# A change to a kernel

A Trainium2 kernel in Tile for eight cores. Each change is traced through the code before it is run; then its result is given, and at the end why.

## The inputs

From the reference program:

~~~python
D_MODEL = 1024
BATCH = 1
SEQ = 512
DEPTH = 2
GRID_W = 64
CTX_LEN = 256
HEAD_DIM = 64
ATTN_DIM = D_MODEL // 2
N_Q_HEADS = ATTN_DIM // HEAD_DIM
N_KV_HEADS = N_Q_HEADS // 4
Q_PER_KV = N_Q_HEADS // N_KV_HEADS
KV_DIM = N_KV_HEADS * HEAD_DIM
GMLP_DIM = D_MODEL - ATTN_DIM
GMLP_GROUP_DIM = 128
N_GMLP_GROUPS = GMLP_DIM // GMLP_GROUP_DIM
CHUNK = 128
MIX_DIM = ATTN_DIM + GMLP_DIM
IN_DIM = ATTN_DIM + 2 * KV_DIM + 2 * GMLP_DIM
FF_DIM = 4 * D_MODEL
Q_BLOCK = 128
ROPE_THETA = 10000.0
EPS = 1e-6
N_MOD = 6
kernel_name = "hybrid_gmlp_gqa_prefix_dit"
_drawn_inputs = setup_float32
def setup_float32(seed: int = 0) -> dict:
    key = jax.random.key(0)
    ks = jax.random.split(key, 17)
    f32 = jnp.float32
    nrm = lambda k, shape, s: (jax.random.normal(k, shape, f32) * s)
    gain = lambda k, shape: 1.0 + 0.02 * jax.random.normal(k, shape, f32)
    return {
        "x": nrm(ks[0], (BATCH, SEQ, D_MODEL), 1.0),
        "c": nrm(ks[1], (BATCH, D_MODEL), 1.0),
        "ctx": nrm(ks[2], (BATCH, CTX_LEN, D_MODEL), 1.0),
        "c_ctx": nrm(ks[3], (D_MODEL,), 1.0),
        "w_mod": nrm(ks[4], (DEPTH, D_MODEL, N_MOD * D_MODEL), D_MODEL ** -0.5),
        "b_mod": nrm(ks[5], (DEPTH, N_MOD * D_MODEL), 0.02),
        "norm1_g": gain(ks[6], (DEPTH, D_MODEL)),
        "w_in": nrm(ks[7], (DEPTH, D_MODEL, IN_DIM), D_MODEL ** -0.5),
        "q_norm_g": gain(ks[8], (DEPTH, HEAD_DIM)),
        "k_norm_g": gain(ks[9], (DEPTH, HEAD_DIM)),
        "gmlp_norm_g": gain(ks[10], (DEPTH, GMLP_DIM)),
        "w_spatial": nrm(ks[11], (DEPTH, N_GMLP_GROUPS, CHUNK, CHUNK), CHUNK ** -0.5),
        "b_spatial": gain(ks[12], (DEPTH, N_GMLP_GROUPS, CHUNK)),
        "w_out": nrm(ks[13], (DEPTH, MIX_DIM, D_MODEL), MIX_DIM ** -0.5),
        "norm2_g": gain(ks[14], (DEPTH, D_MODEL)),
        "w_ff1": nrm(ks[15], (DEPTH, D_MODEL, FF_DIM), D_MODEL ** -0.5),
        "w_ff2": nrm(ks[16], (DEPTH, FF_DIM, D_MODEL), FF_DIM ** -0.5),
    }
def setup_float32(seed=0):
    import zlib
    import numpy as np
    out = dict(_drawn_inputs(seed))
    spreads = {}
    factors = {'ctx': 3.367,
     'norm1_g': 4.145,
     'q_norm_g': 8.0,
     'k_norm_g': 8.0,
     'gmlp_norm_g': 7.095,
     'b_spatial': 7.271,
     'norm2_g': 2.863}
    for name, (base, spread) in spreads.items():
        noise = np.random.default_rng([zlib.crc32(name.encode()), seed]).standard_normal(out[name].shape)
        drawn = base * np.exp(spread * noise) if base else spread * noise
        out[name] = __import__('jax').numpy.asarray(drawn.astype(out[name].dtype))
    for name, factor in factors.items():
        out[name] = (out[name] * factor).astype(out[name].dtype)
    return out
def setup_inputs():
    return {k: jnp.asarray(v).astype(jnp.bfloat16) for k, v in setup_float32(0).items()}
~~~

## The kernel

This version passes the check below.

~~~python
import einops
import numpy as np
import concourse.bass as bass
from concourse import mybir
BF = mybir.dt.bfloat16
F32 = mybir.dt.float32
ACTF = mybir.ActivationFunctionType
ALU = mybir.AluOpType
AX = mybir.AxisListType
ALL = ("core_a", "core_b", "hbm")
GROUPS = [list(range(8))]
EPS = 1e-6
def input_shard_spec():
    return {
        "w_ff1": (None, None, ALL),
        "w_ff2": (None, ALL, None),
        "w_spatial": (None, ("core_a", "core_b"), None, None),
        "b_spatial": (None, ("core_a", "core_b"), None),
        "gmlp_norm_g": (None, ("core_a", "core_b")),
    }
class Dyn:
    def __init__(self, size, **start):
        self.size, self.start = size, start
class Ref:
    def __init__(self, tile, chain, ids, whole=False):
        self.tile, self.chain, self.ids, self.whole = tile, chain, ids, whole
    def _next(self, step, ids, whole=False):
        return Ref(self.tile, self.chain + [step], ids, self.whole or whole)
    def __getitem__(self, key):
        keys = key if isinstance(key, tuple) else (key,)
        whole = False
        plain = []
        for k in keys:
            if isinstance(k, (slice, int)):
                plain.append(k)
            else:
                whole = True
                plain.append(slice(0, k.size))
        dyn = any(isinstance(k, Dyn) for k in keys)
        def step(a, eng):
            if not dyn:
                return a[key]
            return a[tuple(bass.ds(k.start[eng], k.size) if isinstance(k, Dyn) else k for k in keys)]
        return self._next(step, self.ids[tuple(plain)], whole)
    def rearrange(self, pattern, **kw):
        return self._next(lambda a, eng: a.rearrange(pattern, **kw), einops.rearrange(self.ids, pattern, **kw))
    def unsqueeze(self, d):
        return self._next(lambda a, eng: a.unsqueeze(d), np.expand_dims(self.ids, d))
    def broadcast_to(self, shape):
        return self._next(lambda a, eng: a.broadcast_to(shape), np.broadcast_to(self.ids, shape))
    def real(self, eng=None):
        a = self.tile.real()
        for step in self.chain:
            a = step(a, eng)
        return a
    def mask(self):
        t = self.tile
        m = np.zeros(t.free, bool)
        if self.whole:
            m[:] = True
        else:
            m[np.unique(self.ids[0]) % t.free] = True
        first, last = self.ids.reshape(self.ids.shape[0], -1)[[0, -1], 0] // t.free
        return int(first), int(last), m
    @property
    def n(self):
        return int(np.prod(self.ids.shape[1:]))
class Tile:
    def __init__(self, prog, pool, shape, dt, name, tag, bufs):
        self.pool, self.shape, self.dt, self.name, self.tag, self.bufs = pool, shape, dt, name, tag, bufs
        self.psum = pool is prog.psum
        self.free = int(np.prod(shape[1:]))
        self.ap = None
        self.writes, self.reads, self.users = [], [], 0
        self.ids = np.arange(shape[0] * self.free, dtype=np.int32).reshape(shape)
    def __getitem__(self, key):
        return Ref(self, [], self.ids)[key] if key != slice(None) else Ref(self, [lambda a, eng: a[:]], self.ids)
    def real(self):
        if self.ap is None:
            kw = dict(name=self.name)
            if self.tag:
                kw.update(tag=self.tag, bufs=self.bufs)
            self.ap = self.pool.tile(self.shape, self.dt, **kw)
        return self.ap
class Op:
    def __init__(self, eng, emit, dur, lat):
        self.eng, self.emit, self.dur, self.lat = eng, emit, dur, lat
        self.deps, self.outs, self.tiles, self.banks = {}, [], set(), ()
        self.start = self.end = None
        self.xfer = 0.0
        self.load = False
        self.release = 0.0
        self.bias = 0.0
        self.ins = None
class Engine:
    def __init__(self, prog, name, nc_engine):
        self.prog, self.name, self.e = prog, name, nc_engine
    def __getattr__(self, method):
        def call(*args, **kw):
            return self.prog.record({self.name: getattr(self.e, method)}, method, args, kw)
        return call
class Choice:
    def __init__(self, *engines):
        self.engines = engines
    def tensor_copy(self, *args):
        return self.engines[0].prog.record(
            {e.name: e.e.copy if e.name == "ACT" else e.e.tensor_copy for e in self.engines}, "tensor_copy", args, {})
    def tensor_tensor(self, *args):
        return self.engines[0].prog.record({e.name: e.e.tensor_tensor for e in self.engines}, "tensor_tensor", args, {})
class Program:
    def __init__(self, tc, psum):
        self.tc, self.psum, self.ops = tc, psum, []
        self.bias, self.window, self.filler, self.look = 0.0, 5, None, 0.02
    def tile(self, pool, shape, dt, name, tag="", bufs=1):
        return Tile(self, pool, list(shape), dt, name, tag, bufs)
    def touch(self, op, ref, write):
        t = ref.tile
        lo, hi, m = ref.mask()
        op.tiles.add(t)
        for o, l, h, mm in t.writes + (t.reads if write else []):
            if o is not op and l <= hi and lo <= h and (mm & m).any():
                op.deps[o] = True
        (t.writes if write else t.reads).append((op, lo, hi, m))
    def cost(self, eng, method, refs, outs, kw):
        n = max([r.n for r in refs] or [1])
        if method == "dma_start":
            return 0.6
        if eng == "PE":
            return max(0.027, outs[0].n / 1900)
        if eng == "DVE":
            mode = 1.0
            if not any(r.tile.psum for r in refs):
                small = all(r.tile.dt == BF for r in refs)
                if method == "tensor_tensor" and small:
                    mode = 2.0
                if method in ("tensor_copy", "tensor_scalar", "memset"):
                    mode = 4.0 if small else 2.0
            elif method == "tensor_copy" and all(r.tile.dt == BF for r in refs):
                mode = 2.0
            if method == "reciprocal":
                mode = 0.15
            columns = sum(r.n == 1 for r in refs) if method in ("tensor_scalar", "scalar_tensor_tensor") else 0
            return 0.07 + n / 960 / mode + 0.058 * columns
        if eng == "ACT":
            slow = 0.0 if any(r.tile.psum for r in refs if r not in outs) else 0.038
            return 0.055 + n / 1200 + slow + (0.09 if "accum_out" in kw or isinstance(kw.get("scale"), Ref) else 0)
        return 0.03 + n / (1150 if method in ("tensor_copy", "memset") else 390)
    def record(self, engines, method, args, kw):
        refs = [a for a in list(args) + list(kw.values()) if isinstance(a, Ref)]
        outs = [kw["out"]] if "out" in kw else [args[0]]
        outs = [o for o in outs if isinstance(o, Ref)]
        if "accum_out" in kw:
            outs.append(kw["accum_out"])
        reads = [r for r in refs if not any(r is o for o in outs)]
        alts = {e: self.cost(e, method, refs, outs, kw) for e in engines}
        eng = min(alts, key=alts.get)
        def emit():
            real = [a.real(op.eng) if isinstance(a, Ref) else a for a in args]
            rkw = {k: (a.real(op.eng) if isinstance(a, Ref) else a) for k, a in kw.items()}
            return engines[op.eng](*real, **rkw)
        op = Op(eng, emit, alts[eng], 0.2 if eng == "PE" else 0.14)
        op.alts = alts
        if eng == "PE":
            op.cols, op.rows = outs[0].n, args[1].ids.shape[0]
            op.head = outs[0].tile.last_pe.head if kw.get("start") is False else op
        for r in reads:
            self.touch(op, r, False)
        op.banks = tuple({r.tile for r in reads if r.tile.psum})
        for o in outs:
            self.touch(op, o, True)
            if eng == "PE":
                last = getattr(o.tile, "last_pe", None)
                if last is not None:
                    op.deps[last] = True
                o.tile.last_pe = op
        op.bias = self.bias
        self.ops.append(op)
        return op
    def load(self, engine, out, in_, nbytes, after=None, paced=False, release=0.0):
        op = self.record({engine.name: engine.e.dma_start}, "dma_start", (), dict(out=out, in_=in_))
        op.xfer, op.lat, op.release = nbytes / 360e3, 1.5, release
        if after is not None:
            op.deps[after] = True
            op.after = after
        op.load = paced
        return op
    def exchange(self, emit, dst, src, nbytes):
        op = Op("Pool", emit, 0.1, 1.6)
        op.alts = {"Pool": 0.1}
        op.xfer = nbytes / 360e3
        self.touch(op, src, False)
        self.touch(op, dst, True)
        op.bias = self.bias
        self.ops.append(op)
        return op
    def order(self):
        ops = self.ops
        users = {op: [] for op in ops}
        for op in ops:
            for d in op.deps:
                users[d].append(op)
            for t in op.tiles:
                t.users += 1
        tail = {}
        for op in reversed(ops):
            tail[op] = min(op.alts.values()) + op.xfer + max([op.lat + tail[u] for u in users[op]] or [0])
        for op in ops:
            if op.eng == "PE" and op.head is not op:
                tail[op] = max(tail[op], tail[op.head] + 0.01)
        left = {op: len(op.deps) for op in ops}
        slots = {}
        free_at = {}
        dma_free = 0.0
        flight = []
        ready = {e: [] for e in ("PE", "DVE", "ACT", "Pool", "SP")}
        avail = {op: op.release for op in ops}
        for op in ops:
            if not left[op]:
                for e in op.alts:
                    ready[e].append(op)
        clock = {e: 0.0 for e in ready}
        done = []
        for op in ops:
            op.tagged = [t for t in op.tiles if t.tag]
        held = {}
        turns = {}
        columns = {}
        def pe_time(start, op):
            tick = int((start * 1.012 + 9.6) / 3.4133)
            rate = 1200.0
            if columns.get(tick - 1, 0) >= 3060:
                rate = 1950.0 if columns.get(tick - 2, 0) >= 3060 else 2400.0
            columns[tick] = columns.get(tick, 0) + op.cols * op.rows / 128
            return max(0.027, op.cols / rate)
        while any(ready.values()):
            best = None
            for e, lst in ready.items():
                cand = []
                now, s0 = clock[e], 1e9
                for op in lst:
                    s = avail[op]
                    if s < now:
                        s = now
                    if s > s0:
                        continue
                    for t in op.banks:
                        if t in turns:
                            for x, end in turns[t].items():
                                if x != e and end + 0.16 > s:
                                    s = end + 0.16
                    if len(op.alts) > 1 and not all(
                            s + op.alts[e] <= max(avail[op], clock[x]) + d for x, d in op.alts.items()):
                        continue
                    for t in op.tagged:
                        if t not in slots:
                            f = free_at.setdefault(t.tag, [0.0] * t.bufs)
                            s = max(s, min(f)) if f else 1e9
                    if op.load and len(flight) >= self.window:
                        s = max(s, flight[-self.window])
                    if s <= s0:
                        cand.append((s, op))
                        s0 = min(s0, s + self.look)
                if not cand or s0 >= 1e9:
                    continue
                s, op = max((c for c in cand if c[0] <= s0), key=lambda c: tail[c[1]] + c[1].bias)
                if best is None or s < best[0]:
                    best = (s, op, e)
            assert best is not None, "no instruction can start"
            s, op, op.eng = best
            op.dur = pe_time(s, op) if op.eng == "PE" else op.alts[op.eng]
            for e in op.alts:
                ready[e].remove(op)
            for t in op.tiles:
                if t.tag and t not in slots:
                    f = free_at[t.tag]
                    f.remove(min(f))
                    slots[t] = True
            if op.eng == "PE" and self.filler and clock["PE"] > 2.0:
                while s - clock["PE"] > 0.3:
                    f = Op("PE", self.filler, 0.0, 0.0)
                    f.cols, f.rows, f.start = 512, 128, clock["PE"]
                    f.dur = pe_time(f.start, f)
                    clock["PE"] = f.end = f.start + f.dur
                    done.append(f)
            op.start = s
            clock[op.eng] = s + op.dur
            for t in op.banks:
                turns.setdefault(t, {})[op.eng] = s + op.dur
            end = s + op.dur
            if op.xfer:
                begin = max(dma_free, end + (0.7 if op.eng != "Pool" else 0.1))
                dma_free = begin + op.xfer
                end = dma_free
            fin = end + (op.lat if op.xfer else 0)
            if op.load:
                flight.append(fin)
            op.end = fin
            done.append(op)
            for t in op.tiles:
                t.users -= 1
                t_end = held[t] = max(held.get(t, 0), fin)
                if t.tag and t.users == 0:
                    free_at[t.tag].append(t_end + 0.1)
            for u in users[op]:
                lat = 0.0 if op.xfer else op.lat
                if op.eng == "PE" and "PE" in u.alts:
                    lat = 0.0
                avail[u] = max(avail[u], fin + lat)
                left[u] -= 1
                if not left[u]:
                    for e in u.alts:
                        ready[e].append(u)
        self.done = sorted(done, key=lambda o: o.start)
        return self.done
    def emit(self):
        flight = []
        for op in self.order():
            op.ins = op.emit()
            if getattr(op, "after", None) is not None:
                self.sync(op.ins, op.after.ins)
            if op.load:
                if len(flight) >= self.window:
                    self.sync(op.ins, flight[-self.window])
                flight.append(op.ins)
    def sync(self, later, earlier):
        self.tc.add_manual_dep(
            later.ins, earlier.ins.name,
            mybir.DependencyInfo(mybir.DependencyClass.Sync, mybir.DependencyReason.DATA),
            reason="load window")
def rope_table():
    t = np.arange(512)
    inv = 10000.0 ** (-np.arange(16, dtype=np.float32) / 16)
    pos = np.stack([t // 64, t % 64], axis=1).astype(np.float32)
    ang = pos[:, :, None] * inv[None, None, :]
    cos, sin = np.cos(ang), np.sin(ang)
    c = np.stack([cos, cos], axis=2).reshape(512, 64)
    s = np.stack([-sin, sin], axis=2).reshape(512, 64)
    tab = np.stack([c, s], axis=1).reshape(2, 2, 128, 2, 64)
    both = np.stack([tab, tab[:, ::-1]])
    return np.ascontiguousarray(both.transpose(0, 3, 1, 2, 4, 5)).astype(np.float32)
def kernel(tc, ins, outs):
    nc = tc.nc
    with tc.sbuf_pool(name="const", bufs=1) as cp, tc.sbuf_pool(name="work", bufs=2) as wp, \
            tc.psum_pool(name="psB", bufs=1) as pb:
        body(tc, nc, ins, outs, cp, wp, pb)
def body(tc, nc, ins, outs, cp, wp, pb):
    prog = Program(tc, pb)
    V, S, G, T, SY = (Engine(prog, n, e) for n, e in (
        ("DVE", nc.vector), ("ACT", nc.scalar), ("Pool", nc.gpsimd), ("PE", nc.tensor), ("SP", nc.sync)))
    def ct(name, shape, dt=F32):
        return prog.tile(cp, shape, dt, name)
    def wt(tag, shape, dt=F32, bufs=2):
        return prog.tile(wp, shape, dt, tag, tag, bufs)
    VS, VG = Choice(V, S), Choice(V, G)
    def nbytes(ref):
        return ref.ids.size * (2 if ref.tile.dt == BF else 4)
    def p1(shape, dt=F32):
        return prog.tile(pb, shape, dt, "p1", "p1", 7)
    BIAS = dict(s00=-101.0, x00=-14.0, c00=-48.0, h00=10.0, h01=78.0, h02=164.0, u00=-43.0, q00=124.0, t00=38.0, g00=7.0, o00=93.0, f00=-43.0, n00=-203.0, q01=155.0, t01=195.0, g01=47.0, o01=150.0, f01=274.0, n01=135.0, q02=166.0, t02=7.0, g02=8.0, o02=-29.0, f02=-157.0, n02=-40.0, q10=12.0, t10=58.0, g10=-79.0, o10=-69.0, f10=76.0, n10=-47.0, q11=-198.0, t11=-129.0, g11=-250.0, o11=-193.0, f11=-53.0, n11=-287.0, q12=109.0, p00=-59.0, a00=-31.0, p01=127.0, a01=45.0, p02=-49.0, a02=-143.0, p10=-62.0, a10=-116.0, p11=-345.0, a11=-150.0, m00=-11.0, m10=35.0)
    def rank(stage, l, g):
        prog.bias = BIAS.get(f"{stage}{l}{g}", 0.0)
    nc.scalar.preload_act_table_set("natural_log_exp_and_others")
    ctab = nc.inline_tensor(rope_table(), name="rope_tab")
    cc_r = ct("cc_r", [16, 128], BF)
    prog.load(SY, cc_r[0:8], ins["c"][:, :].rearrange("o (k p) -> (o k) p", p=128), 4096)
    prog.load(S, cc_r[8:16], ins["c_ctx"][:].rearrange("(k p) -> k p", p=128), 4096)
    wmod = [prog.tile(cp, [128, 8, 768], BF, "wmod0", "wmod", 1)]
    pid_s = nc.sync.partition_id()
    wm = ins["w_mod"]
    def mod_src(l, col, n):
        return wm[l].rearrange("(k p) n -> p k n", p=128)[:, :, bass.ds(col + pid_s * n, n)]
    prog.load(SY, wmod[0][:, :, 0:256], mod_src(0, 0, 256), nbytes(wmod[0][:, :, 0:256]))
    x_buf = prog.tile(cp, [128, 8, 1024], BF, "x_tok", "wout", 1)
    x_tok = x_buf[0:16, 0:6, :]
    xv = ins["x"][:, :, :].rearrange("o (c s i) d -> (o s) i c d", c=4, s=8, i=16)
    cv = ins["ctx"][:, :, :].rearrange("o (c s i) d -> (o s) i c d", c=2, s=8, i=16)
    prog.load(SY, x_tok[:, 4:6, :], cv[bass.ds(pid_s, 1)].rearrange("o i c d -> (o i) c d"), nbytes(x_tok[:, 4:6, :]))
    prog.load(SY, x_tok[:, 0:4, :], xv[bass.ds(pid_s, 1)].rearrange("o i c d -> (o i) c d"), nbytes(x_tok[:, 0:4, :]))
    jg = pid_s // 2
    jk = pid_s // 4
    pid_v = nc.vector.partition_id()
    hv = (pid_v % 2) * 16
    hw = 16 - hv
    vec = ct("vec", [128, 128], BF)
    prog.load(S, vec[0:96, :], ins["b_mod"][:, :].rearrange("l (a p) -> (l a) p", p=128), nbytes(vec[0:96, :]), release=2.0)
    prog.load(S, vec[96:112, :], ins["norm1_g"][:, :].rearrange("l (a p) -> (l a) p", p=128), nbytes(vec[96:112, :]), release=2.0)
    ident = ct("ident", [128, 128], BF)
    G.memset(ident[:], 1.0)
    G.affine_select(out=ident[:], in_=ident[:], compare_op=ALU.is_equal, fill=0.0, base=0,
                    pattern=[[-1, 128]], channel_multiplier=1)
    ones = ct("ones", [128, 128], BF)
    V.memset(ones[:], 1.0 / 1024)
    zeros = ct("zeros", [128, 512], BF)
    G.memset(zeros[:], 0.0)
    idle = prog.tile(pb, [128, 512], F32, "idle")
    prog.filler = lambda: nc.tensor.matmul(idle[:].real(), ones[:].real(), zeros[:].real(), start=True, stop=True)
    rank("s", 0, 0)
    th = ct("th", [128, 16])
    pc = p1([128, 16], BF)
    T.transpose(pc[:], cc_r[:], ident[0:16, 0:16])
    cf = ct("cf", [128, 16])
    V.tensor_copy(cf[:], pc[:])
    V.tensor_scalar(th[:], cf[:], -40.0, None, ALU.max)
    S.activation(th[:], th[:], ACTF.Exp, scale=-1.0)
    S.activation(th[:], th[:], ACTF.Ln, bias=1.0)
    S.activation(th[:], th[:], ACTF.Exp, scale=-1.0)
    sc = ct("sc", [128, 2, 8], BF)
    V.tensor_tensor(sc[:].rearrange("p y k -> p (y k)"), th[:], cf[:], ALU.mult)
    prog.bias = 0.0
    win, win_u, wout = [], [], []
    wi = ins["w_in"]
    def load(dst, src, ev=None):
        prog.load(SY, dst, src, nbytes(dst), ev, paced=True)
    def load_in(l, ev=None):
        w = ct(f"win{l}", [128, 8, 384], BF)
        u = ct(f"wu{l}", [128, 8, 128], BF)
        src = wi[l].rearrange("(k p) n -> p k n", p=128)
        for i, (dst, col, n) in enumerate((
                (w[:, :, 320:384], 512 + jk * 64, 64), (w[:, :, 128:192], 640 + jk * 64, 64),
                (w[:, :, 192:320], jg * 128, 128), (w[:, :, 0:128], 1280 + jg * 128, 128),
                (u[:], 768 + jg * 128, 128))):
            prog.load(SY, dst, src[:, :, bass.ds(col, n)], 2 * nbytes(dst),
                      ev if l or i >= 3 else None, paced=l > 0)
        win.append(w); win_u.append(u)
    def load_out(l, ev=None):
        w = prog.tile(cp, [128, 8, 1024], BF, f"wout{l}", "wout", 1)
        src = ins["w_out"][l].rearrange("(k p) n -> p k n", p=128)
        for h in range(8):
            load(w[:, h:h + 1], src[:, h:h + 1], ev)
        wout.append(w)
    wf1 = [ct(f"wf1_{l}", [128, 8, 512], BF) for l in range(2)]
    wf2 = [ct(f"wf2_{l}", [128, 4, 1024], BF) for l in range(2)]
    def load_f1(l, ev=None):
        a = wf1[l]
        src = ins["w_ff1"][l].rearrange("(k p) n -> p k n", p=128)
        for h in range(4):
            load(a[:, 2 * h:2 * h + 2], src[:, 2 * h:2 * h + 2], ev)
    def load_f2(l, ev=None):
        c = wf2[l]
        src = ins["w_ff2"][l].rearrange("(k p) n -> p k n", p=128)
        for h in range(4):
            load(c[:, h:h + 1], src[:, h:h + 1], ev)
    def load_mod0(ev):
        for h in range(4):
            load(wmod[0][:, 2 * h:2 * h + 2, 256:768], mod_src(0, 2048, 512)[:, 2 * h:2 * h + 2], ev)
    def load_mod1(ev):
        w = prog.tile(cp, [128, 8, 768], BF, "wmod1", "wmod", 1)
        for h in range(4):
            load(w[:, 2 * h:2 * h + 2], mod_src(1, 0, 768)[:, 2 * h:2 * h + 2], ev)
        wmod.append(w)
    pid_a = nc.scalar.partition_id()
    hs = pid_a % 2
    own_other = (Dyn(16, DVE=hv, ACT=hs * 16), Dyn(16, DVE=hw, ACT=16 - hs * 16))
    def small(dst, src, release):
        prog.load(SY, dst, src, nbytes(dst), release=release)
    tab = ct("tab", [128, 2, 2, 2, 64])
    gq = ct("gq", [128, 2, 64], BF)
    gk = ct("gk", [128, 2, 64], BF)
    small(gq[:], ins["q_norm_g"][:, :].unsqueeze(0).broadcast_to([128, 2, 64]), 4.0)
    small(gk[:], ins["k_norm_g"][:, :].unsqueeze(0).broadcast_to([128, 2, 64]), 4.0)
    small(tab[:], ctab[bass.ds(pid_s % 2, 1)].rearrange("o p g s t d -> (o p) g s t d"), 4.0)
    wsp = ct("wsp", [128, 2, 128], BF)
    small(wsp[:], ins["w_spatial"][:, :, :, :].rearrange("l o p q -> p (l o) q"), 10.0)
    bsp = ct("bsp", [128, 2, 128], BF)
    small(bsp[:], ins["b_spatial"][:, :, :].rearrange("l o p -> o l p").broadcast_to([128, 2, 128]), 10.0)
    gng_r = ct("gng_r", [2, 128], BF)
    small(gng_r[:], ins["gmlp_norm_g"][:, :], 10.0)
    vec2 = ct("vec2", [16, 128], BF)
    small(vec2[:], ins["norm2_g"][:, :].rearrange("l (a p) -> (l a) p", p=128), 10.0)
    RM = [ct("RM0a", [128, 8, 4]), ct("RM0b", [128, 8, 8]), ct("RM1", [128, 8, 12])]
    H = [[[ct(f"H{b}_{g}_{q}", [128, 8, 128], BF) for q in range(2)] for g in range(3)] for b in range(2)]
    RX = [[ct(f"RX{l}_{g}", [128, 16, 16], BF) for g in range(3 if l == 0 else 2)] for l in range(2)]
    RF = [[ct(f"RF_{g}_{q}", [128, 8, 128], BF) for q in range(2)] for g in range(3)]
    shared = [t[:].real() for t in RM + sum(H[0] + H[1] + RF, []) + RX[0] + RX[1] + [wf1[0], wf2[0]]]
    with tc.collective(replica_groups=GROUPS, shared_outs=shared, sems=54) as cc:
        sems = iter(cc.sems)
        def send(dst, src, **kw):
            s = next(sems)
            def emit():
                d = dst.real()
                ins = cc.remote_dma_broadcast_einops(d, src.real(), remote_sem=s, **kw)
                cc.wait_inc(s, ins, acquire=[d])
            prog.exchange(emit, dst, src, nbytes(dst))
        def ag(dst, src):
            send(dst, src, repeat="R p f -> S p R f")
        def a2a(dst, src):
            send(dst, src, rearrange="R p S f -> S p R f")
        vecT = ct("vecT", [128, 128])
        gng = ct("gng", [128, 2])
        M = [ct(f"M{l}", [128, 6, 8, 2]) for l in range(2)]
        A = [ct(f"A{l}", [128, 2, 8, 2]) for l in range(2)]
        def mod_send(l, b0, b1, rm):
            n = b1 - b0
            ps = p1([128, n, 2])
            for b in range(n):
                for k in range(8):
                    T.matmul(ps[:, b, :], wmod[l][:, k, (b0 + b) * 128:(b0 + b + 1) * 128], sc[:, :, k], start=(k == 0), stop=(k == 7))
            mp = ct(f"mp{l}_{b0}", [128, 2 * n])
            ev = VS.tensor_copy(mp[:], ps[:].rearrange("p b y -> p (b y)"))
            ag(rm[:], mp[:])
            return ev
        def mod_recv(l, f0, f1, rm, norms):
            m = M[l]
            m2 = m[:].rearrange("p a k y -> p (a k) y")[:, f0:f1]
            V.tensor_tensor(m2, rm[:].rearrange("p r (b y) -> p (r b) y", y=2), vecT[:, l * 48 + f0:l * 48 + f1].unsqueeze(2).broadcast_to([128, f1 - f0, 2]), ALU.add)
            for n in norms:
                gcol = vecT[:, 96 + n * 16 + l * 8:96 + n * 16 + l * 8 + 8]
                V.scalar_tensor_tensor(A[l][:, n], m[:, 1 + 3 * n], 1.0, gcol.unsqueeze(2).broadcast_to([128, 8, 2]), ALU.add, ALU.mult)
        rank("s", 0, 0)
        load_in(0, mod_send(0, 0, 2, RM[0]))
        rank("x", 0, 0)
        X = [ct(f"X{g}", [128, 8, 32]) for g in range(3)]
        for g in (2, 0, 1):
            px = p1([128, 8, 32], BF)
            for k in range(8):
                for e in range(2):
                    T.transpose(px[:, k, e * 16:e * 16 + 16], x_tok[:, 2 * g + e, k * 128:(k + 1) * 128], ident[0:16, 0:16])
            VS.tensor_copy(X[g][:], px[:])
        pv = p1([128, 112], BF)
        T.transpose(pv[:], vec[0:112, :], ident[0:112, 0:112])
        VS.tensor_copy(vecT[:, 0:112], pv[:])
        def bk(a):
            return a.unsqueeze(2).broadcast_to(list(a.ids.shape) + [32])
        def ln_exp(dst, src, scale):
            S.activation(dst, src, ACTF.Ln, bias=EPS, scale=scale)
            S.activation(dst, dst, ACTF.Exp, scale=-0.5)
        def rstd_of(g):
            sq = wt("sq", [128, 8, 32], BF)
            S.activation(sq[:], X[g][:], ACTF.Square)
            ss = p1([128, 32])
            for k in range(8):
                T.matmul(ss[:], ones[:], sq[:, k, :], start=(k == 0), stop=(k == 7))
            rs = wt("rs", [128, 32], bufs=3)
            ln_exp(rs[:], ss[:], 1.0)
            return rs
        def norm_send(l, n, g, hb, scaled=None):
            y = 1 if g == 2 else 0
            rs = None if scaled else rstd_of(g)
            t = wt("nt", [128, 8, 32])
            if scaled is None:
                VG.tensor_tensor(t[:], X[g][:], bk(A[l][:, n, :, y]), ALU.mult)
            for q in range(2):
                k = slice(4 * q, 4 * q + 4)
                if scaled is None:
                    VG.tensor_tensor(t[:, k], t[:, k], rs[:].unsqueeze(1).broadcast_to([128, 4, 32]), ALU.mult)
                else:
                    VG.tensor_tensor(t[:, k], scaled[:, k], bk(A[l][:, n, k, y]), ALU.mult)
                hs_ = wt("hsend", [128, 4, 32], BF, bufs=4)
                ev = VG.tensor_tensor(hs_[:], t[:, k], bk(M[l][:, 3 * n, k, y]), ALU.add)
                ag(H[hb][g][q][:], hs_[:].rearrange("p k t -> p (k t)"))
            return ev
        TC, TS = [], []
        def tables(l):
            tcl = ct(f"TC{l}", [128, 3, 4, 64])
            tsl = ct(f"TS{l}", [128, 2, 4, 64])
            gs = wt("gains", [128, 2, 64])
            gw = wt("gains_sw", [128, 2, 64])
            V.tensor_scalar(gs[:, 0], gq[:, l], 0.125, None, ALU.mult)
            V.tensor_copy(gs[:, 1], gk[:, l])
            a, b = (t[:].rearrange("p e (a b f) -> p (e a) b f", a=2, b=2) for t in (gs, gw))
            for h in range(2):
                VG.tensor_copy(b[:, :, h], a[:, :, 1 - h])
            for e in range(2):
                VG.tensor_copy(tcl[:, 2, 2 * e:2 * e + 2], gs[:, e].unsqueeze(1).broadcast_to([128, 2, 64]))
            for dst, gg, t in ((tcl, gs, 0), (tsl, gw, 1)):
                for e in range(2):
                    src = tab[:, :, :, t] if e else tab[:, :, 0, t].unsqueeze(2).broadcast_to([128, 2, 2, 64])
                    G.tensor_tensor(dst[:, 0:2, 2 * e:2 * e + 2], src,
                                    gg[:, e].unsqueeze(1).unsqueeze(1).broadcast_to([128, 2, 2, 64]), ALU.mult)
            TC.append(tcl); TS.append(tsl)
        wsT = ct("wsT", [128, 2, 128], BF)
        def late_consts():
            for ll in range(2):
                pw = p1([128, 128], BF)
                T.transpose(pw[:], wsp[:, ll, :], ident[:])
                VS.tensor_copy(wsT[:, ll, :], pw[:])
            pg = p1([128, 2], BF)
            T.transpose(pg[:], gng_r[:], ident[0:2, 0:2])
            VS.tensor_copy(gng[:], pg[:])
            pg = p1([128, 16], BF)
            T.transpose(pg[:], vec2[:], ident[0:16, 0:16])
            VS.tensor_copy(vecT[:, 112:128], pg[:])
        cidx = {2: 0, 0: 2, 1: 4}
        kT, Vt, qT = [], [], []
        for l in range(2):
            k_ = ct(f"kT{l}", [65, 6, 128], BF)
            v_ = ct(f"V{l}", [128, 6, 65], BF)
            G.memset(k_[64:65], 1.0)
            G.memset(v_[:, :, 64:65], 1.0)
            kT.append(k_); Vt.append(v_)
            qT.append(ct(f"qT{l}", [65, 3, 2, 128], BF))
        MS = [[ct(f"MS{l}_{g}", [128, 2, 8, 16], BF) for g in range(3 if l == 0 else 2)] for l in range(2)]
        HPs = {}
        def repack(l, g):
            HP = wt("HP", [128, 2, 8, 128], BF, bufs=3)
            for q in range(2):
                Hg = H[0][g][q][:].rearrange("p r (k t) -> p r k t", k=4)
                for e, off in enumerate(own_other):
                    ev = VS.tensor_copy(HP[:, e, 4 * q:4 * q + 4].rearrange("p k (r t) -> p r k t", r=8), Hg[:, :, :, off])
            HPs[l, g] = HP
            return ev
        def qkv(l, g, hasq):
            HP, w = HPs[l, g], win[l]
            pz = p1([128, 6, 64])
            for e in range(2):
                for k in range(8):
                    if e == 0:
                        if hasq:
                            o, r = pz[:, 1:5], w[:, k, 128:384].rearrange("p (b d) -> p b d", d=64)
                        else:
                            o, r = pz[:, 1:5:3], w[:, k, 128:384].rearrange("p (b d) -> p b d", d=64)[:, 0:4:3]
                    else:
                        o, r = pz[:, 0:6:5], w[:, k, 128:384].rearrange("p (b d) -> p b d", d=64)[:, 0:4:3]
                    T.matmul(o, HP[:, e, k, :], r, start=(k == 0), stop=(k == 7))
            q0 = 0 if hasq else 2
            z = wt("z", [128, 4, 64])
            rs = wt("rsk", [128, 4])
            junk = wt("junk", [128, 64], BF)
            VS.tensor_copy(z[:, q0:], pz[:, 2 + q0:])
            for e in range(q0, 4):
                S.activation(junk[:], z[:, e], ACTF.Square, accum_out=rs[:, e:e + 1])
            ln_exp(rs[:, q0:], rs[:, q0:], 1.0 / 64)
            VS.tensor_copy(Vt[l][:, cidx[g]:cidx[g] + 2, 0:64], pz[:, 0:2])
            t1 = wt("t1", [128, 4, 64])
            V.tensor_tensor(t1[:, q0:], z[:, q0:], TC[l][:, g, q0:], ALU.mult)
            if g != 2:
                t2 = wt("t2", [128, 4, 64])
                zz = z[:, q0:].rearrange("p e (a b f) -> p (e a) b f", a=2, b=2)
                to = t2[:, q0:].rearrange("p e (a b f) -> p (e a) b f", a=2, b=2)
                tt = TS[l][:, g, q0:].rearrange("p e (a b f) -> p (e a) b f", a=2, b=2)
                for b in range(2):
                    VG.tensor_tensor(to[:, :, b], zz[:, :, 1 - b], tt[:, :, b], ALU.mult)
                VG.tensor_tensor(t1[:, q0:], t1[:, q0:], t2[:, q0:], ALU.add)
            qk = wt("qk", [128, 4, 64], BF)
            V.tensor_tensor(qk[:, q0:], t1[:, q0:], rs[:, q0:].unsqueeze(2).broadcast_to([128, 4 - q0, 64]), ALU.mult)
            pt = p1([64, 2, 128], BF)
            for e in (2, 3):
                T.transpose(pt[:, 3 - e, :], qk[:, e, :], ident[:])
            VS.tensor_copy(kT[l][0:64, cidx[g]:cidx[g] + 2, :], pt[:])
            if hasq:
                pt = p1([64, 2, 128], BF)
                for e in range(2):
                    T.transpose(pt[:, e, :], qk[:, e, :], ident[:])
                VS.tensor_copy(qT[l][0:64, g], pt[:])
        def gmlp(l, g):
            HP = HPs[l, g]
            pgu = p1([128, 256])
            for k in range(8):
                T.matmul(pgu[:, 0:128], HP[:, 0, k, :], win[l][:, k, 0:128], start=(k == 0), stop=(k == 7))
            for k in range(8):
                T.matmul(pgu[:, 128:256], win_u[l][:, k, :], HP[:, 0, k, :], start=(k == 0), stop=(k == 7))
            sg = wt("sg", [128, 256])
            S.activation(sg[:], pgu[:], ACTF.Square)
            V.scalar_tensor_tensor(sg[:], sg[:], 1.0 / 0.044715, pgu[:], ALU.add, ALU.mult)
            V.tensor_scalar(sg[:], sg[:], -590.0, None, ALU.max)
            S.activation(sg[:], sg[:], ACTF.Exp, scale=-2.0 * 0.7978845608028654 * 0.044715)
            S.activation(sg[:], sg[:], ACTF.Ln, bias=1.0)
            S.activation(sg[:], sg[:], ACTF.Exp, scale=-1.0)
            gu = wt("gu", [128, 2, 128])
            V.tensor_tensor(gu[:].rearrange("p a f -> p (a f)"), sg[:], pgu[:], ALU.mult)
            st = wt("st", [128, 6])
            V.bn_stats(st[:], gu[:, 0])
            mv = wt("mv", [128, 2])
            V.bn_aggr(mv[:], st[:])
            ln_exp(mv[:, 1:2], mv[:, 1:2], 1.0)
            gn = wt("gn", [128, 128], BF)
            V.tensor_scalar(gn[:], gu[:, 0], mv[:, 0:1], mv[:, 1:2], ALU.subtract, ALU.mult)
            pm = p1([128, 128])
            T.matmul(pm[:], gn[:], wsT[:, l, :], start=True, stop=True)
            tm = wt("tm", [128, 128])
            V.scalar_tensor_tensor(tm[:], pm[:], gng[:, l:l + 1], bsp[:, l, :], ALU.mult, ALU.add)
            VG.tensor_tensor(MS[l][g][:, 1], tm[:].rearrange("p (s i) -> p s i", s=8), gu[:, 1].rearrange("p (s i) -> p s i", s=8), ALU.mult)
        def attn_max(l, g):
            cut = (0, 2) if g == 2 else (0, 2, 6) if l else (0, 4, 6)
            nb = len(cut) - 1
            mx = wt("mx", [128, 2, 2], BF)
            for hd in range(2):
                for b in range(nb):
                    ps = p1([128, (cut[b + 1] - cut[b]) * 128])
                    T.matmul(ps[:], qT[l][0:64, g, hd, :], kT[l][0:64, cut[b]:cut[b + 1], :].rearrange("p c t -> p (c t)"), start=True, stop=True)
                    V.tensor_reduce(mx[:, b, hd:hd + 1], ps[:], AX.X, ALU.max, negate=True)
            if nb == 2:
                V.tensor_tensor(mx[:, 0], mx[:, 0], mx[:, 1], ALU.min)
            pr = p1([65, 2, 128], BF)
            for hd in range(2):
                T.transpose(pr[64:65, hd, :], mx[:, 0, hd:hd + 1], ident[:])
            VS.tensor_copy(qT[l][64:65, g], pr[64:65])
        def attn_out(l, g):
            nk = 2 if g == 2 else 6
            PT = wt("PT", [128, 6, 2, 128], BF)
            for b in range(0, nk, 2):
                ps = p1([128, 2, 256])
                for c in range(2):
                    T.matmul(ps[:, c, :], kT[l][:, b + c, :], qT[l][:, g].rearrange("p h t -> p (h t)"), start=True, stop=True)
                S.activation(PT[:, b:b + 2].rearrange("p c h t -> p (c h t)"), ps[:].rearrange("p c t -> p (c t)"), ACTF.Exp)
            po = p1([128, 2, 65])
            for hd in range(2):
                for c in range(nk):
                    T.matmul(po[:, hd, :], PT[:, c, hd, :], Vt[l][:, c, :], start=(c == 0), stop=(c == nk - 1))
            sm = wt("sm", [128, 2])
            V.reciprocal(sm[:], po[:, :, 64])
            o = wt("o", [128, 2, 64], BF)
            V.tensor_tensor(o[:], po[:, :, 0:64], sm[:].unsqueeze(2).broadcast_to([128, 2, 64]), ALU.mult)
            pot = p1([128, 128], BF)
            T.transpose(pot[:], o[:].rearrange("p h d -> p (h d)"), ident[:])
            VS.tensor_copy(MS[l][g][:, 0], pot[:].rearrange("p (s i) -> p s i", s=8))
        def mix_send(l, g, t):
            a2a(RX[l][g][:, 8 * t:8 * t + 8], MS[l][g][:, t])
        def outproj(l, g, t):
            y = 1 if g == 2 else 0
            rx = RX[l][g][:, 8 * t:8 * t + 8].rearrange("p (j h) i -> p j h i", h=2)
            py = p1([128, 8, 32])
            for n in range(8):
                for j in range(4):
                    T.matmul(py[:, n, :], wout[l][:, 4 * t + j, n * 128:(n + 1) * 128], rx[:, j], start=(j == 0), stop=(j == 3))
            d = wt("yt", [128, 8, 32])
            V.tensor_tensor(d[:], py[:], bk(M[l][:, 2, :, y]), ALU.mult)
            V.tensor_tensor(X[g][:], X[g][:], d[:], ALU.add)
            if t:
                return
            return norm_send(l, 1, g, 1)
        def pieces(l, g):
            return ((0, 4), (4, 6), (6, 8)) if (l, g) == (1, 1) else ((0, 4), (4, 8))
        def part(t, a, b, w=32, rows=slice(0, 128)):
            flat = t[rows].rearrange("p r f -> p (r f)") if len(t.shape) == 3 else t[rows].rearrange("p r n t -> p (r n t)")
            return flat[:, a % 4 * 8 * w:a % 4 * 8 * w + (b - a) * 8 * w].rearrange("p (r f) -> p r f", r=8)
        def ff(l, g):
            y = 1 if g == 2 else 0
            Hg = [H[1][g][q][:].rearrange("p r (k t) -> p r k t", k=4) for q in range(2)]
            h1 = wt("h1", [128, 4, 256], BF)
            for m in range(4):
                pf = p1([128, 256])
                for k in range(8):
                    T.matmul(pf[:], wf1[l][:, k, m * 128:(m + 1) * 128], Hg[k // 4][:, :, k % 4, :], start=(k == 0), stop=(k == 7))
                rl = wt("rl", [128, 256], BF)
                S.activation(rl[:], pf[:], ACTF.Relu)
                V.tensor_tensor(h1[:, m], rl[:], rl[:], ALU.mult)
            for np_ in range(4):
                if np_ % 2 == 0:
                    FS = wt("FS", [128, 8, 4, 32], BF, bufs=4)
                for ni in range(2):
                    n = np_ * 2 + ni
                    pf = p1([128, 256])
                    for k in range(4):
                        T.matmul(pf[:], wf2[l][:, k, n * 128:(n + 1) * 128], h1[:, k, :], start=(k == 0), stop=(k == 3))
                    a, b = next(p for p in pieces(l, g) if p[0] <= n < p[1])
                    o = part(FS, a, b).rearrange("p s (n t) -> p s n t", t=32)[:, :, n - a, :]
                    i = pf[:].rearrange("p (s t) -> p s t", s=8)
                    gate = M[l][:, 5, n, y:y + 1]
                    if np_ % 2 == ni:
                        S.activation(o, i, ACTF.Copy, scale=gate)
                    else:
                        V.tensor_scalar(o, i, gate, None, ALU.mult)
                for a, b in pieces(l, g):
                    if b == 2 * np_ + 2:
                        a2a(part(RF[g][a // 4], a, b), part(FS, a, b))
        def ff_sum(g, a, b):
            pr = p1([128, b - a, 32])
            src = part(RF[g][a // 4], a, b)
            for r in range(8):
                T.matmul(pr[:].rearrange("p n t -> p (n t)"), ident[:], src[:, r, :], start=(r == 0), stop=(r == 7))
            return pr
        def vector_sum(g, a, b):
            src = RF[g][a // 4][:]
            acc = wt("yt", [128, 8, 32])
            two = acc[:].rearrange("p k t -> p (k t)").rearrange("p (r f) -> p r f", r=2)
            VG.tensor_tensor(two, src[:, 0:2], src[:, 2:4], ALU.add)
            VG.tensor_tensor(two, two, src[:, 4:6], ALU.add)
            VG.tensor_tensor(two, two, src[:, 6:8], ALU.add)
            for r in range(2):
                VG.tensor_tensor(X[g][:, a:b], X[g][:, a:b], acc[:, 4 * r:4 * r + 4], ALU.add)
        SUMS = (0, 1)
        def next_norm(l, g):
            for a, b in pieces(l, g):
                if g in SUMS:
                    vector_sum(g, a, b)
                    continue
                V.tensor_tensor(X[g][:, a:b], X[g][:, a:b], ff_sum(g, a, b)[:], ALU.add)
            norm_send(l + 1, 0, g, 0)
        def room(g, a, b, r):
            t = (wf1, wf2)[g][0]
            flat = t[r].rearrange("p a f -> p (a f)")
            return flat[:, a % 4 * 1024:a % 4 * 1024 + (b - a) * 1024].rearrange("p (r f) -> p r f", r=8)
        def finish(l, g):
            ov = outs[0][:, :, :].rearrange("o (c s i) f -> o c i s f", c=4, s=8, i=16)
            xo = wt("xo", [64, 512], BF, bufs=1)
            for a, b in pieces(l, g):
                q = a // 4
                r = slice(q * 32, q * 32 + 32)
                n = b - a
                xb = wt("xb", [128, 4, 32], BF)
                V.tensor_tensor(xb[:, 0:n], X[g][:, a:b], ff_sum(g, a, b)[:], ALU.add)
                px = p1([64, n, 128], BF)
                for k in range(n):
                    T.transpose(px[r, k, :], xb[:, k, :], ident[:])
                piece = xo[r, a % 4 * 128:a % 4 * 128 + n * 128]
                VS.tensor_copy(piece, px[r].rearrange("p a f -> p (a f)"))
                ag(room(g, a, b, r), piece)
                for e in range(2):
                    prog.load(SY if e else S, ov[0, 2 * g + e, :, :, a * 128:b * 128],
                              room(g, a, b, slice(q * 32 + e * 16, q * 32 + (e + 1) * 16)), 32768 * n)
        rank("c", 0, 0)
        mod_recv(0, 0, 16, RM[0], [0])
        rank("x", 0, 0)
        scaled = {}
        for g in (2, 0, 1):
            scaled[g] = wt(("t1", "t2", "yt")[g], [128, 8, 32])
            VG.tensor_tensor(scaled[g][:], X[g][:], rstd_of(g)[:].unsqueeze(1).broadcast_to([128, 8, 32]), ALU.mult)
        for g in (2, 0, 1):
            rank("h", 0, g)
            norm_send(0, 0, g, 0, scaled[g])
        rank("u", 0, 0)
        tables(0)
        late_consts()
        def mix(l, g):
            rank("t", l, g)
            attn_max(l, g)
            rank("a", l, g)
            attn_out(l, g)
            mix_send(l, g, 0)
            rank("g", l, g)
            gmlp(l, g)
            mix_send(l, g, 1)
        for g in (2, 0, 1):
            rank("q", 0, g)
            ev = repack(0, g)
            qkv(0, g, True)
            if g == 2:
                mix(0, 2)
        prog.bias = 0.0
        load_mod0(ev)
        load_out(0, ev); load_f1(0, ev); load_f2(0, ev)
        rank("m", 0, 0)
        mod_send(0, 2, 6, RM[1])
        for g in (0, 1):
            mix(0, g)
        prog.bias = 0.0
        mod_recv(0, 16, 48, RM[1], [1])
        for g in (2, 0, 1):
            rank("o", 0, g)
            rank("p", 0, g)
            outproj(0, g, 1)
            rank("o", 0, g)
            ev = outproj(0, g, 0)
        prog.bias = 0.0
        load_mod1(ev); load_in(1, ev); load_f1(1, ev); load_f2(1, ev); load_out(1, ev)
        tables(1)
        for g in (2, 0, 1):
            rank("f", 0, g)
            ff(0, g)
        rank("m", 1, 0)
        mod_send(1, 0, 6, RM[2])
        mod_recv(1, 0, 48, RM[2], [0, 1])
        for g in (2, 0, 1):
            rank("n", 0, g)
            next_norm(0, g)
            rank("q", 1, g)
            repack(1, g)
            qkv(1, g, g != 2)
        for g in (0, 1):
            mix(1, g)
        for g in (0, 1):
            rank("o", 1, g)
            rank("p", 1, g)
            outproj(1, g, 1)
            rank("o", 1, g)
            outproj(1, g, 0)
        for g in (0, 1):
            rank("f", 1, g)
            ff(1, g)
        for g in (0, 1):
            rank("n", 1, g)
            finish(1, g)
        with tc.manual_schedule():
            prog.emit()
~~~

## The check

Each version is built for the chip and then run in the instruction-level simulator with its race detector on. The run must end, and the outputs must be finite and agree with the reference within bounds. A version can fail by a data race, a semaphore race, a deadlock, NaN or inf, wrong values, a read of memory that it has not written, or a refusal by the build. The simulator fills memory that was never written with NaN and refuses most reads of bytes that still belong to an earlier tile. Tile gives a tile its slot at its first write; tiles of one tag take their slots in the order in which the code first writes them, while other ready work may be reordered; a deadlock over slots is found when the kernel is built.

## Change 1, to the kernel above

~~~diff
--- before.py
+++ after.py
@@ -275,7 +275,7 @@
                     f = free_at[t.tag]
                     f.remove(min(f))
                     slots[t] = True
-            if op.eng == "PE" and self.filler and clock["PE"] > 2.0:
+            if op.eng == "PE" and self.filler and self.filler_needs.end is not None and clock["PE"] > max(2.0, self.filler_needs.end):
                 while s - clock["PE"] > 0.3:
                     f = Op("PE", self.filler, 0.0, 0.0)
                     f.cols, f.rows, f.start = 512, 128, clock["PE"]
@@ -356,7 +356,7 @@
         return ref.ids.size * (2 if ref.tile.dt == BF else 4)
     def p1(shape, dt=F32):
         return prog.tile(pb, shape, dt, "p1", "p1", 7)
-    BIAS = dict(s00=-101.0, x00=-14.0, c00=-48.0, h00=10.0, h01=78.0, h02=164.0, u00=-43.0, q00=124.0, t00=38.0, g00=7.0, o00=93.0, f00=-43.0, n00=-203.0, q01=155.0, t01=195.0, g01=47.0, o01=150.0, f01=274.0, n01=135.0, q02=166.0, t02=7.0, g02=8.0, o02=-29.0, f02=-157.0, n02=-40.0, q10=12.0, t10=58.0, g10=-79.0, o10=-69.0, f10=76.0, n10=-47.0, q11=-198.0, t11=-129.0, g11=-250.0, o11=-193.0, f11=-53.0, n11=-287.0, q12=109.0, p00=-59.0, a00=-31.0, p01=127.0, a01=45.0, p02=-49.0, a02=-143.0, p10=-62.0, a10=-116.0, p11=-345.0, a11=-150.0, m00=-11.0, m10=35.0)
+    BIAS = dict(s00=-101.0, x00=-14.0, c00=-48.0, h00=10.0, h01=73.0, h02=164.0, u00=-43.0, q00=124.0, t00=38.0, g00=7.0, o00=93.0, f00=-43.0, n00=-203.0, q01=150.0, t01=190.0, g01=45.0, o01=145.0, f01=269.0, n01=130.0, q02=166.0, t02=7.0, g02=8.0, o02=-29.0, f02=-157.0, n02=-20.0, q10=12.0, t10=58.0, g10=-79.0, o10=-69.0, f10=76.0, n10=-47.0, q11=-198.0, t11=-129.0, g11=-250.0, o11=-173.0, f11=-53.0, n11=-287.0, q12=109.0, p00=-59.0, a00=-31.0, p01=117.0, a01=40.0, p02=-49.0, a02=-143.0, p10=-62.0, a10=-116.0, p11=-345.0, a11=-150.0, m00=-11.0, m10=-5.0, v00=124.0, w00=124.0, b00=7.0, z00=-203.0, v01=150.0, w01=150.0, b01=82.0, z01=130.0, v02=166.0, w02=166.0, b02=8.0, z02=-40.0, v10=17.0, w10=-28.0, b10=-79.0, v11=-198.0, w11=-198.0, b11=-250.0, v12=109.0)
     def rank(stage, l, g):
         prog.bias = BIAS.get(f"{stage}{l}{g}", 0.0)
     nc.scalar.preload_act_table_set("natural_log_exp_and_others")
@@ -391,7 +391,9 @@
     ones = ct("ones", [128, 128], BF)
     V.memset(ones[:], 1.0 / 1024)
     zeros = ct("zeros", [128, 512], BF)
-    G.memset(zeros[:], 0.0)
+    prog.bias = 1000.0
+    prog.filler_needs = G.memset(zeros[:], 0.0)
+    prog.bias = 0.0
     idle = prog.tile(pb, [128, 512], F32, "idle")
     prog.filler = lambda: nc.tensor.matmul(idle[:].real(), ones[:].real(), zeros[:].real(), start=True, stop=True)
     rank("s", 0, 0)
@@ -583,12 +585,15 @@
         cidx = {2: 0, 0: 2, 1: 4}
         kT, Vt, qT = [], [], []
         for l in range(2):
-            k_ = ct(f"kT{l}", [65, 6, 128], BF)
+            k_ = ct(f"kT{l}", [128, 6, 128], BF)
+            q_ = ct(f"qT{l}", [128, 3, 2, 128], BF)
+            G.memset(k_[64:128], 0.0)
+            G.memset(q_[64:128], 0.0)
             v_ = ct(f"V{l}", [128, 6, 65], BF)
             G.memset(k_[64:65], 1.0)
             G.memset(v_[:, :, 64:65], 1.0)
             kT.append(k_); Vt.append(v_)
-            qT.append(ct(f"qT{l}", [65, 3, 2, 128], BF))
+            qT.append(q_)
         MS = [[ct(f"MS{l}_{g}", [128, 2, 8, 16], BF) for g in range(3 if l == 0 else 2)] for l in range(2)]
         HPs = {}
         def repack(l, g):
@@ -620,7 +625,9 @@
             for e in range(q0, 4):
                 S.activation(junk[:], z[:, e], ACTF.Square, accum_out=rs[:, e:e + 1])
             ln_exp(rs[:, q0:], rs[:, q0:], 1.0 / 64)
+            rank("v", l, g)
             VS.tensor_copy(Vt[l][:, cidx[g]:cidx[g] + 2, 0:64], pz[:, 0:2])
+            rank("q", l, g)
             t1 = wt("t1", [128, 4, 64])
             V.tensor_tensor(t1[:, q0:], z[:, q0:], TC[l][:, g, q0:], ALU.mult)
             if g != 2:
@@ -638,6 +645,7 @@
                 T.transpose(pt[:, 3 - e, :], qk[:, e, :], ident[:])
             VS.tensor_copy(kT[l][0:64, cidx[g]:cidx[g] + 2, :], pt[:])
             if hasq:
+                rank("w", l, g)
                 pt = p1([64, 2, 128], BF)
                 for e in range(2):
                     T.transpose(pt[:, e, :], qk[:, e, :], ident[:])
@@ -658,6 +666,7 @@
             S.activation(sg[:], sg[:], ACTF.Exp, scale=-1.0)
             gu = wt("gu", [128, 2, 128])
             V.tensor_tensor(gu[:].rearrange("p a f -> p (a f)"), sg[:], pgu[:], ALU.mult)
+            rank("b", l, g)
             st = wt("st", [128, 6])
             V.bn_stats(st[:], gu[:, 0])
             mv = wt("mv", [128, 2])
@@ -677,7 +686,7 @@
             for hd in range(2):
                 for b in range(nb):
                     ps = p1([128, (cut[b + 1] - cut[b]) * 128])
-                    T.matmul(ps[:], qT[l][0:64, g, hd, :], kT[l][0:64, cut[b]:cut[b + 1], :].rearrange("p c t -> p (c t)"), start=True, stop=True)
+                    T.matmul(ps[:], qT[l][:, g, hd, :], kT[l][:, cut[b]:cut[b + 1], :].rearrange("p c t -> p (c t)"), start=True, stop=True)
                     V.tensor_reduce(mx[:, b, hd:hd + 1], ps[:], AX.X, ALU.max, negate=True)
             if nb == 2:
                 V.tensor_tensor(mx[:, 0], mx[:, 0], mx[:, 1], ALU.min)
@@ -776,6 +785,7 @@
                     vector_sum(g, a, b)
                     continue
                 V.tensor_tensor(X[g][:, a:b], X[g][:, a:b], ff_sum(g, a, b)[:], ALU.add)
+            rank("z", l, g)
             norm_send(l + 1, 0, g, 0)
         def room(g, a, b, r):
             t = (wf1, wf2)[g][0]
~~~

### Trace

1. Hunks in order.
 - `order()`: the filler guard adds `self.filler_needs.end is not None` and `clock["PE"] > max(2.0, self.filler_needs.end)`. It touches only filler matmuls on `idle`.
 - `BIAS`: changed numbers plus new keys for v, w, b, z. It touches priorities only.
 - `G.memset(zeros[:], 0.0)` is recorded with bias 1000 and its op kept as `prog.filler_needs`.
 - `kT` and `qT` grow from 65 to 128 partitions. Pool memsets zero rows 64 to 127 of both, and the old 1.0 memset of `k_[64:65]` follows.
 - `qkv`: `rank("v")`, `rank("q")`, `rank("w")` around copies of `pz` and `pt`.
 - `gmlp`: `rank("b")` before `bn_stats`.
 - `attn_max`: operands go from `[0:64]` to all 128 rows.
 - `next_norm`: `rank("z")` before `norm_send`.

2. Filler guard. Is `filler_needs` an object with `.end`? `Engine.__getattr__` returns `self.prog.record(...)`, and `record` ends in `return op`. `Op.__init__` sets `self.start = self.end = None`, and `order()` sets `op.end = fin`. The attribute is absent from `Program.__init__`, but `body` assigns it before `prog.emit()` runs. The short-circuit on None keeps the comparison numeric.

3. Do fillers read `zeros` and `ones` only after writing? A filler gets `f.start = clock["PE"]`, above the memset's end, and `done` is sorted by start, so the memset is emitted first. The memset costs about 0.03 + 512/1150 = 0.48 µs. For `ones`, `V.memset(ones[:], 1.0 / 1024)` has no dependency and nothing else on DVE is ready at time 0, so it starts there, well before 2.0. Real synchronisation then follows from Tile seeing the writes earlier in the emitted stream. The new guard is stricter than the old one, so no earlier filler appears.

4. Bias 1000. At time 0 Pool has the dependency-free memsets, among them `ident` and `zeros`. `zeros` goes first and `ident` slips about half a microsecond. Its users carry `op.deps` on it, so they only start later. `prog.bias = 0.0` follows, then `rank("s", 0, 0)`. Nothing leaks into later ops.

5. Shapes of `kT` and `qT`. Per partition: `kT` 6·128·2 = 1536 bytes, `qT` 3·2·128·2 = 1536 bytes, as before. Only the partition count changes, so the space is the same. Both are untagged tiles of `const`, so no slot contention arises.

6. Who writes each row of `kT`? Rows 0 to 63 come from `VS.tensor_copy(kT[l][0:64, cidx[g]:cidx[g] + 2, :], pt[:])`. Rows 64 to 127 are zeroed, then row 64 becomes 1.0. Could the zero land after the one? `touch` finds the overlap at row 64 and adds `op.deps[o]`, so the 1.0 memset is emitted second, and Tile tracks the same write-after-write. Partition 64 belongs to Q7 core 4 in both, so even the Trainium skill's warning about different cores does not bite. The final state is row 64 = 1, rows 65 to 127 = 0.

7. Who writes each row of `qT`? Rows 0 to 63 of slice g come from the copy under `if hasq`. Rows 64 to 127 are zeroed for all three slices. Row 64 of slice g later receives `VS.tensor_copy(qT[l][64:65, g], pr[64:65])`. For l = 1, g = 2, `hasq` is false, so rows 0 to 63 stay unwritten. Is that slice read? `for g in (0, 1): mix(1, g)` leaves it out. No unwritten read.

8. The widened product in `attn_max`. At the two or four matmuls, row 64 of q must still be 0, because row 64 of k is 1. The copy that puts the negative maximum there depends on `pr`, the transposes, `mx`, and the reductions of every `ps` of both heads. Additionally `touch` on the write records all earlier readers of that region. So each matmul sees 0·1 in row 64 and 0·0 below, and the score is the old one. Slice g is addressed separately, so g = 0 writing row 64 does not reach g = 1.

9. Trips of that loop. l = 0, g = 2: cut (0, 2), one block of 256 columns reading chunks 0 and 1, which `cidx[2] = 0` fills before `mix(0, 2)`. l = 0, g = 0: cut (0, 4, 6), 512 and 256 columns; chunks 2 to 5 are filled by the recorded `qkv` of g = 0 and 1. l = 1, g = 1: cut (0, 2, 6), 256 and 512. 512 fp32 is one 2 KiB bank, the limit that the Trainium skill's PSUM page gives for one matmul. K = 128 with both operands starting at partition 0 is legal.

10. `attn_out` was not edited but its `kT[l][:, b + c, :]` and `qT[l][:, g]` now cover 128 rows. Row 64 gives 1·(−max), rows 65 to 127 give 0·0. The exponent argument is unchanged. The zero memsets are also dependencies through `touch`, so NaN fill cannot reach the product.

11. Legality of the new memsets. GpSimd writes SBUF bf16 at start partition 64 over 64 partitions; PSUM is not involved. Their cost is about 0.7 µs each, on Pool, delaying at most the exchanges queued there.

12. Could new priorities reorder something unprotected? `done` is a topological order: `avail[u]` is at least the end of every dependency, so a consumer never precedes its producer. `tail` plus bias only selects among ready ops. Cross-core buffer reuse rests on data: `H[0][g]` of layer 1 is sent after `RF` from every core, which needs `H[1][g]`, which needs each core's `MS[0][g]`, which needs its `repack(0, g)`. `room` reuses `wf1[0]` and `wf2[0]` only after layer 1 attention, which needs kT from all three groups of ff(0). No bias alters that chain.

13. Slots under the new order. `p1` has 7 banks plus `idle`, 8 in all. With `rank("v")`, could `pz` be held for ever? Its readers, the `z` copy and the `Vt` copy, need no further `p1` tile beyond a free engine. `pgu` ends at the `gu` multiply, before `pm` asks for a bank. In layer 0 the `py` tiles wait on `M[0]` from `mod_send`, but there are six of them, leaving a seventh bank for `mod_send`'s `ps`. `order()` claims a slot only when one is free. A stall stays a small possibility, since the whole schedule cannot be computed by hand.

14. Rank leakage. After `rank("w")` the next caller sets its own rank: `mix` sets t, the loops set q or n, or reset to 0. After `b` the `mix_send` keeps b, which is only a priority. Missing keys fall to 0.0 through `.get`. `next(sems)` is called at record time, and no send is added, so semaphore assignment is unchanged.

15. Weighing. The riskiest new access is the full-height read in `attn_max`, closed by `G.memset(q_[64:128], 0.0)` and by the write-after-read order on `qT[l][64:65, g]`. The residual risk is a slot stall from the altered priorities, for which no cycle was found. The forecast is a pass.

Verdict before the run: it passes the check (chance of passing: 88 in 100).

### Result

The version passed the check.

## Why change 1 passed

A near version read memory that it had not written, or went out of bounds:

~~~text
concourse.bass_interp.WorkerFailure: Worker process crashed during simulation: 1 (exit code 1), 2 (exit code 1), 3 (exit code 1), 4 (exit code 1), 5 (exit code 1), 6 (exit code 1), 7 (exit code 1)
Worker 1 raised RuntimeError: Attempt to read data for sbuf tensor zeros_173 (id: 45) accessed memory that's uninitialized
(The other workers' errors are in this exception's `raised`, and on stderr.)
~~~

From that version to this one (the hunks that bear on the fault; 5 others are left out):

~~~diff
--- before.py
+++ after.py
@@ -276,5 +276,5 @@
                     f.remove(min(f))
                     slots[t] = True
-            if op.eng == "PE" and self.filler and clock["PE"] > 2.0:
+            if op.eng == "PE" and self.filler and self.filler_needs.end is not None and clock["PE"] > max(2.0, self.filler_needs.end):
                 while s - clock["PE"] > 0.3:
                     f = Op("PE", self.filler, 0.0, 0.0)
@@ -392,5 +392,7 @@
     V.memset(ones[:], 1.0 / 1024)
     zeros = ct("zeros", [128, 512], BF)
-    G.memset(zeros[:], 0.0)
+    prog.bias = 1000.0
+    prog.filler_needs = G.memset(zeros[:], 0.0)
+    prog.bias = 0.0
     idle = prog.tile(pb, [128, 512], F32, "idle")
     prog.filler = lambda: nc.tensor.matmul(idle[:].real(), ones[:].real(), zeros[:].real(), start=True, stop=True)
~~~

The edit could most easily have broken at the PE filler, a matmul that reads `zeros` but is never recorded. `touch` therefore gives it no dependency on the `zeros` memset, and only emission order, `sorted(done, key=lambda o: o.start)`, protects the read.

With no recorded user, that memset's `tail` is only its own 0.475 µs, so ready Pool work with recorded users outranks it. Change 1 adds four zero memsets of `kT` and `qT`, each 0.03 + 768/1150 = 0.70 µs.

By the code's cost model (not run), the memsets and `affine_select` ahead of it sum to about 1.97 µs in the earlier passing kernel and 4.76 µs with the additions. By the same model the one `cc_r` transpose leaves `clock["PE"]` near 2.85 µs, past the old test `clock["PE"] > 2.0`. Fillers could then be emitted before the memset.

The near version keeps that test and unbiased memset, and its message names `zeros_173` as uninitialized. Here bias 1000 starts the memset first, and `clock["PE"] > max(2.0, self.filler_needs.end)` makes every filler start after its end. The deciding rule comes from the code and the message: memory must be written before it is read. The earlier kernel was protected only by the 2.0 test together with its shorter Pool queue.

On a chip. No chip run of this version is shown, and a pass in the simulator leaves that open.

The trace in hindsight. The forecast was right. Step 3 decided it: the guard and the sort by start put the memset before every filler.

Step 6 is false: "Partition 64 belongs to Q7 core 4 in both". Cores count from the operand's start partition; both memsets start at 64, so it is core 0 in both. Same core still holds.

Step 11 is false: "delaying at most the exchanges queued there". The memsets also compete with `ident` and `affine_select`, and with `zeros` where its memset carries no bias, as in the near version.

Of the accesses, step 15 weighed only new ones, and the near version failed on an old one, the filler's read of `zeros`.

Step 13's slot doubt rested on a schedule not computed; the pass settles it for this schedule.

To carry over. When work is added to an engine in a kernel that schedules itself, check every instruction emitted outside the dependency record, such as a filler matmul, for a line that orders it after the writes of its operands.
